# A change to a kernel

A Trainium2 kernel in Tile. Each change is traced through the code before it is run; then its result is given, and at the end why.

## The inputs

From the reference program:

~~~python
D_MODEL = 1024
BATCH = 1
SEQ = 2048
DEPTH = 1
N_META = 16
GRID_W = 64
HEAD_DIM = 64
N_Q_HEADS = 8
N_KV_HEADS = 2
GQA_GROUP = N_Q_HEADS // N_KV_HEADS
ATTN_WIDTH = N_Q_HEADS * HEAD_DIM
KV_WIDTH = N_KV_HEADS * HEAD_DIM
FOURIER_GROUPS = 8
FOURIER_GROUP_DIM = 64
FOURIER_WIDTH = FOURIER_GROUPS * FOURIER_GROUP_DIM
MIX_WIDTH = FOURIER_WIDTH + ATTN_WIDTH
IN_WIDTH = 2 * FOURIER_WIDTH + ATTN_WIDTH + 2 * KV_WIDTH + ATTN_WIDTH
SPLIT_POINTS = (FOURIER_WIDTH, 2 * FOURIER_WIDTH, 2 * FOURIER_WIDTH + ATTN_WIDTH,
                2 * FOURIER_WIDTH + ATTN_WIDTH + KV_WIDTH,
                2 * FOURIER_WIDTH + ATTN_WIDTH + 2 * KV_WIDTH)
Q_BLOCK = 128
ROPE_THETA = 10000.0
AXIS_ROT_DIM = HEAD_DIM // 2
AXIS_N_FREQ = AXIS_ROT_DIM // 2
EPS = 1e-6
CHUNK = 64
QBLK = 128
P_DIM = 256
MLA_HEADS = 8
Q_LORA = 256
KV_LORA = 128
NOPE_D = 64
ROPE_D = 32
V_D = 64
ML_HEADS = 4
ML_HD = 128
ML_W = ML_HEADS * ML_HD
CONV_K = 4
MIX_W = MLA_HEADS * V_D + ML_W
TOP_K = 2
def setup_inputs(seed=0):
    out = dict(first_inputs(seed))
    for name, value in second_inputs(seed + 1).items():
        if name != "x":
            out[name + "_2"] = value
    return out
def setup_inputs(seed=0):
    import zlib
    import numpy as np
    out = dict(_drawn_inputs(seed))
    spreads = {}
    factors = {'b_fmix': 3.063,
     'q_norm_g': 8.0,
     'k_norm_g': 8.0,
     'q_norm_g_2': 5.097,
     'kv_norm_g_2': 4.708,
     'b_igate_2': 64.0,
     'ml_skip_2': 12.637,
     'b_router_group_2': 55.755,
     'b_router_expert_2': 23.401,
     'norm_ple_g_2': 38.911,
     'conv_b_2': 6.967,
     'mh_norm_g_2': 6.497,
     'norm_ffn_g_2': 3.478}
    for name, (base, spread) in spreads.items():
        noise = np.random.default_rng([zlib.crc32(name.encode()), seed]).standard_normal(out[name].shape)
        drawn = base * np.exp(spread * noise) if base else spread * noise
        out[name] = __import__('jax').numpy.asarray(drawn.astype(out[name].dtype))
    for name, factor in factors.items():
        out[name] = (out[name] * factor).astype(out[name].dtype)
    return out
~~~

## The kernel

This version passes the check below. Parts that the changes do not touch are left out, as marked.

~~~python
import itertools
import math
from contextlib import ExitStack
import numpy as np
import concourse.bass as bass
import concourse.tile as tile
from concourse import mybir
from concourse.masks import make_identity
F32 = mybir.dt.float32
F32R = mybir.dt.float32r
BF = mybir.dt.bfloat16
I32 = mybir.dt.int32
AF = mybir.ActivationFunctionType
ALU = mybir.AluOpType
AX = mybir.AxisListType
PSUM = bass.MemoryType.PSUM
EPS = 1e-6
S = 2048
NM = 16
L = S + NM
D = 1024
class Env:
# ... lines 23 to 34 left out
    def scratch(self, name, shape):
        if name not in self.d:
            self.d[name] = self.nc.dram_tensor("scr_" + name, list(shape), F32, kind="Internal").ap()
        return self.d[name]
    def constants(self, pool):
# ... lines 40 to 44 left out
        self.ones = pool.tile([128, 64], F32, name="ones")
        nc.gpsimd.memset(self.ones, 1.0)
# ... lines 47 to 52 left out
def split(e, hi, lo, src, scale=None, eng=None):
    nc = e.nc
    if scale is None:
        nc.scalar.activation(hi, src, AF.Copy)
        (eng or nc.vector).tensor_tensor(lo, src, f32(hi), op=ALU.subtract)
    else:
        nc.scalar.activation(hi, src, AF.Copy, scale=scale)
# ... lines 60 to 65 left out
def rstd_pow(e, ssq, n):
    nc = e.nc
    nc.vector.tensor_scalar(ssq, ssq, 1.0 / n, EPS, op0=ALU.mult, op1=ALU.add)
    nc.gpsimd.tensor_tensor(ssq, ssq, e.mhalf[:ssq.shape[0], :ssq.shape[1]], op=ALU.pow)
def rstd(e, pool, ssq, n):
    nc = e.nc
    v = pool.tile(list(ssq.shape), F32, name="rs_v")
    r = pool.tile(list(ssq.shape), F32, name="rs_r")
    nc.vector.tensor_scalar(v, ssq, 1.0 / n, EPS, op0=ALU.mult, op1=ALU.add)
    nc.vector.reciprocal(ssq, v)
    nc.scalar.activation(r, ssq, AF.Sqrt)
    nc.vector.tensor_mul(v, v, r)
    nc.vector.tensor_mul(v, v, r)
    nc.vector.tensor_scalar(v, v, -0.5, 1.5, op0=ALU.mult, op1=ALU.add)
# ... lines 80 to 86 stand in the diff
POOL_Z = range(17)
def phase_a(e, beside):
    nc, tc, d = e.nc, e.tc, e.d
    FIN = e.scratch("FIN", [L, 512])
    FG = e.scratch("FG", [512, S])
    AG = e.scratch("AG", [512, S])
    QT = e.scratch("QT", [512, S])
    KT = e.scratch("KT", [128, L])
    V = e.scratch("V", [L, 128])
    w_in = d["w_in"][0]
    x = d["x"][0]
    with ExitStack() as st:
# ... lines 99 to 101 left out
        ld = pool("a_ld", 2)
# ... lines 103 to 106 left out
        ut.append(early.enter_context(e.pool("a_u1", 1)))
        wk = early.enter_context(e.pool("a_wk", 2))
# ... lines 109 to 115 left out
        chunks = [("fin", 0, 512), ("kv", 1536, 256), ("q", 1024, 512), ("fg", 512, 512), ("ag", 1792, 512)]
        U = {}
        pend = []
        budget = iter(range(HEAD))
        mhi = cst.tile([128, 8, 16], F32R, name="mhi")
        mlo = cst.tile([128, 8, 16], F32R, name="mlo")
        def prep(t):
            n = NM if t == 16 else 128
# ... lines 124 to 145 left out
        def qk_post(name, p, t, n, r0):
# ... lines 147 to 151 left out
            nc.vector.reduce_sum(ss[:n, :nh], sq[:n, :nh], axis=AX.X)
# ... lines 153 to 157 left out
            if t != 16:
                cs = ld.tile([128, 2, 64], F32, name="cs")
                nc.sync.dma_start(cs, d["rope1"][r0:r0 + 128])
                t1 = wk.tile([128, 8, 64], F32, name="t1", bufs=3)
                t2 = wk.tile([128, 8, 64], F32, name="t2", bufs=1)
                nc.vector.tensor_mul(t1[:, :nh], qn[:, :nh], cs[:, 0:1, :].to_broadcast([128, nh, 64]))
# ... lines 164 to 169 left out
                nc.vector.tensor_add(t1[:, :nh], t1[:, :nh], t2[:, :nh])
                src = t1
            pend.append((name, src, nh, n, r0))
        def qk_store():
            name, src, nh, n, r0 = pend.pop(0)
# ... lines 175 to 179 left out
            nc.scalar.activation(qt[:, :nh // 2, :n], pp[:, :nh // 2, :n], AF.Copy)
# ... lines 181 to 186 left out
        for half in range(2):
            toks = list(range(8 * half, 8 * half + 8)) + ([16] if half == 0 else [])
            for ci, (name, c0, cn) in enumerate(chunks):
                whi = wp.tile([128, 8, 512], F32R, name="whi")
                wlo = wp.tile([128, 8, 512], F32R, name="wlo")
                for k in range(8):
                    ws = ld.tile([128, 512], F32, name="ws", bufs=3)
                    nc.sync.dma_start(ws[:, :cn], w_in[k * 128:(k + 1) * 128, c0:c0 + cn])
                    split(e, whi[:, k, :cn], wlo[:, k, :cn], ws[:, :cn], gcol[:, k:k + 1])
                if name in ("fin", "kv", "q"):
                    for i, t in enumerate(toks):
                        n = NM if t == 16 else 128
# ... lines 199 to 213 left out
                        if name == "fin":
                            ev = ev_.tile([128, 512], F32, name="ev")
                            nc.vector.tensor_copy(ev[:n], p[:n])
                            l0 = 0 if t == 16 else NM + t * 128
                            nc.sync.dma_start(FIN[l0:l0 + n, :], ev[:n])
                            continue
                        if name == "kv":
                            vv = wk.tile([128, 128], F32, name="vv")
                            nc.scalar.activation(vv[:n], p[:n, 128:256], AF.Copy)
# ... lines 223 to 228 left out
                else:
                    dst = FG if name == "fg" else AG
                    for m in range(4):
                        for q in range(2 * half, 2 * half + 2):
                            if half == 0 and name == "ag" and q == 0:
# ... lines 234 to 247 left out
def rope1_table():
# ... lines 249 to 253 left out
    ang = np.concatenate([row[:, None] * fr, col[:, None] * fr], axis=-1)
    c, s = np.cos(ang.astype(np.float64)), np.sin(ang.astype(np.float64))
    t = np.stack([np.repeat(c, 2, axis=1), np.stack([-s, s], axis=-1).reshape(S, 64)], axis=1)
    return t.astype(np.float32)
def fourier_tables():
# ... lines 259 to 261 left out
    for a in range(24):
        for j in range(2):
            l = 2 * a + j + 48 * l2
            for k2 in range(22):
                ang = tau * ((k2 * l) % L) / L
# ... lines 267 to 278 left out
    nrm = 1.0 / math.sqrt(L * 64)
# ... lines 280 to 285 left out
def fourier(e, psum, side):
    nc, d = e.nc, e.d
    FIN = e.scratch("FIN", [L, 512])
# ... lines 289 to 291 left out
    with ExitStack() as st:
# ... lines 293 to 304 left out
        with e.pool("b_1", 2, side=side) as wk:
            m1 = wk.tile([86, 24, 88], F32, name="m1", bufs=1)
            nc.sync.dma_start(m1, d["dft1"])
            for a in range(24):
# ... lines 309 to 315 left out
                nc.scalar.activation(y, p[:88], AF.Copy)
# ... lines 317 to 324 left out
        wk = pool("b_2", 2)
        for c in range(4):
            fr = wk.tile([128, 2, 48, 43], F32, name="fr", bufs=1)
            y2 = wk.tile([96, 22, 128], F32, name="y2", bufs=1)
            nc.sync.dma_start(y2, YD.rearrange("k r c -> r k c")[:, :, c * 128:(c + 1) * 128])
            for k2 in range(22):
                nq = 2 if k2 == 0 else 4
                p = psum()[:, :192].rearrange("p (q k) -> p q k", q=4)
                nc.tensor.matmul(p[:, :nq, :], y2[:, k2], m2[:, :nq * 48], start=True, stop=True)
                nc.scalar.activation(fr[:, :, :, k2], p[:, 0:2, :], AF.Copy)
                if k2:
                    nc.vector.tensor_copy(fr[:, :, :, 43 - k2], p[:, 2:4, :])
# ... lines 337 to 343 stand in the diff
                    nc.tensor.matmul(p, ab[:, r, c, :], frf[:, r, NM + q * 512:NM + (q + 1) * 512], start=r == 0, stop=r == 1)
                o = wk.tile([128, 512], F32, name="o")
                nc.vector.scalar_tensor_tensor(o, p, bf[:, c:c + 1], fg, op0=ALU.add, op1=ALU.mult)
                nc.sync.dma_start(MIXT[c * 128:(c + 1) * 128, q * 512:(q + 1) * 512], o)
                yield
def phase_c(e, side):
    nc, tc, d = e.nc, e.tc, e.d
    AG = e.scratch("AG", [512, S])
    QT = e.scratch("QT", [512, S])
    KT = e.scratch("KT", [128, L])
    V = e.scratch("V", [L, 128])
# ... lines 355 to 360 stand in the diff
        near = lambda n, b, **k: st.enter_context(e.pool(n, b, side=other, **k))
        far = lambda n, b, **k: st.enter_context(e.pool(n, b, side=side, **k))
        qp = [far("c_q0", 1)]
        kp = [far("c_k0", 1)]
        ld = far("c_ld", 1)
        hd = far("c_hd", 3)
        pmx = far("c_pmx", 2, space=PSUM)
        K = {}
        Q = {}
        def load_kv(g):
            kh = kp[g].tile([128, L], F32R, name="kh")
            kl = kp[g].tile([65, L], F32R, name="kl")
            for half in range(2):
                kf = ld.tile([128, L // 2], F32, name="kf")
                c = slice(half * (L // 2), (half + 1) * (L // 2))
                for r in range(2):
                    nc.sync.dma_start(kf[r * 64:(r + 1) * 64], KT[g * 64:(g + 1) * 64, c])
                nc.scalar.activation(kh[:, c], kf, AF.Copy)
                nc.vector.tensor_sub(kl[0:64, c], kf[0:64], f32(kh[0:64, c]))
            nc.vector.tensor_copy(kl[64:65, :].rearrange("p (a b) -> p a b", b=48), e.ones[64:65, None, :48].to_broadcast([1, 43, 48]))
            vf = ld.tile([128, 17, 64], F32, name="vf")
            nc.sync.dma_start(vf[:, :16, :], V[:S, g * 64:(g + 1) * 64].rearrange("(t p) c -> p t c", p=128))
            nc.sync.dma_start(vf[:NM, 16, :], V[S:L, g * 64:(g + 1) * 64])
            vv = kp[g].tile([128, 17, 128], F32R, name="vv")
            for p, sl in ((128, slice(0, 16)), (NM, slice(16, 17))):
                split(e, vv[:p, sl, :64], vv[:p, sl, 64:], vf[:p, sl])
# ... lines 387 to 393 stand in the diff
            t2 = q.tile([65, QB], F32R, name="t2")
            nc.scalar.activation(t1[0:64], qf, AF.Copy)
            nc.scalar.activation(t2[0:64], qf, AF.Copy)
            nc.vector.tensor_sub(t1[64:128], qf, f32(t1[0:64]))
            ag = q.tile([64, QB], F32, name="ag")
# ... lines 399 to 414 stand in the diff
            nc.vector.reduce_max(m, mx, axis=AX.X)
            return m
        def max_turn(u, m):
            t2 = Q[u][1]
            p = pmx.tile([128, 512], F32, name="pmx")
            nc.tensor.transpose(p[:8, :128], m, e.ident)
            nm = hd.tile([8, 128], F32R, name="nm")
            nc.vector.tensor_scalar(nm, p[:8, :128], -1.0, None, op0=ALU.mult)
            nc.gpsimd.dma_start(t2[64:65, :].rearrange("p (a b) -> p a b", b=128), nm)
        NU = 8 * NB
# ... lines 425 to 431 stand in the diff
        yield
        qp.append(far("c_q1", 1))
        beside = fourier(e, lambda: pmx.tile([128, 512], F32, name="pmx"), side)
        kp.append(near("c_k1", 1))
        qp.append(near("c_q2", 1))
        wk = near("c_wk", 3)
        pss = near("c_ps", 2, space=PSUM)
        po = near("c_po", 2, space=PSUM)
        load_q(1)
        P, A, Z = {}, {}, {}
        def scores(u, i):
            kh, kl, vv = K[u // NB // 4]
            t1, t2, ag, mx = Q[u]
            k0, n = KTS[i]
            p = pss.tile([128, QB], F32, name="ps")
            for j in range(QB // 512):
                c = slice(j * 512, (j + 1) * 512)
# ... lines 449 to 455 stand in the diff
            ph = wk.tile([128, QB], F32R, name="ph", bufs=4)
            pl = wk.tile([128, QB], F32R, name="pl", bufs=4)
# ... lines 458 to 464 stand in the diff
            n = KTS[i][1]
            ph, pl = P.pop((u, i))
            if i == 0:
                A[u] = [po.tile([128, 512], F32, name="acc") for j in range(QB // 512)]
            for j in range(QB // 512):
                if j:
                    between()
                c = slice(j * 512, (j + 1) * 512)
                if i:
                    nc.tensor.matmul(A[u][j][:64], vv[:n, i, :64], pl[:n, c], start=False, stop=False)
                nc.tensor.matmul(A[u][j], vv[:n, i], ph[:n, c], start=i == 0, stop=i == 16)
                if i == 0:
                    nc.tensor.matmul(A[u][j][:64], vv[:n, i, :64], pl[:n, c], start=False, stop=False)
            if i == 16:
                finish(u)
        def finish(u):
            h, b = divmod(u, NB)
            ag = Q[u][2]
            z = Z.pop(u)
            o = wk.tile([64, QB], F32, name="o", bufs=OB)
            for j, acc in enumerate(A.pop(u)):
# ... lines 486 to 525 stand in the diff
                    next(beside, None)
        for n in range(len(steps) - LAG, len(steps)):
            values(*steps[n], lambda: None)
        for _ in beside:
            pass
def load_split(*args, **kw):
    g = split_steps(*args, **kw)
    w = next(g)
# ... lines 534 to 559 left out
def project_out(e, MIX, w, res, g, name, post, early):
    nc, tc, d = e.nc, e.tc, e.d
    with ExitStack() as st:
# ... lines 563 to 566 left out
        ld = pool("ld", 2)
# ... lines 568 to 572 left out
        def load(t):
            mf = ld.tile([128, 8, 128], F32, name="mf")
            nc.sync.dma_start(mf, MIX.rearrange("(k p) s -> p k s", p=128)[:, :, t * 128:(t + 1) * 128])
            M[t] = mf
        def halve(t):
            mh = mp[t > 0].tile([128, 8, 128], F32R, name="mh")
            ml = mp[t > 0].tile([128, 8, 128], F32R, name="ml")
            split(e, mh, ml, M.pop(t))
            return mh, ml
        W = []
        for j in range(2):
            W.append(load_split(e, wp, stage, w, 1024, 512, f"w{j}", c0=j * 512))
# ... lines 585 to 593 left out
        mp.append(pool("m1", 2))
# ... lines 595 to 598 left out
        nc.sync.dma_start(gb, bcast_row(g, 128, D))
        run = post(wk2, sm, pt, gb)
        for t in range(16):
# ... lines 602 to 611 left out
            y = y_.pop() if y_ else op.tile([128, D], F32, name="y")
# ... lines 613 to 631 left out
def phase_e(e, then):
# ... lines 633 to 642 left out
    with ExitStack() as st:
        pool = lambda n, b, **k: st.enter_context(e.pool(n, b, **k))
        cst = pool("e_cst", 1)
        ld = pool("e_ld", 3)
        ut = pool("e_ut", 2)
        wk = pool("e_wk", 2)
# ... lines 649 to 656 left out
        nc.sync.dma_start(gq[:, :256], bcast_row(d["q_norm_g_2"], 128, 256))
        nc.sync.dma_start(gq[:, 256:], bcast_row(d["kv_norm_g_2"], 128, 128))
# ... lines 659 to 661 left out
        for k in range(8):
            ws = ld.tile([128, 512], F32, name="ws")
# ... lines 664 to 667 left out
        fh, fl = load_split(e, wp, ld, w_in, 1024, 1024, "f", gcol, 416)
# ... lines 669 to 677 left out
        def prep(g):
            hi = ut.tile([128, 8, GB], F32R, name="uhi")
            lo = ut.tile([128, 8, GB], F32R, name="ulo")
            for i in range(GB // 128):
                t = g * (GB // 128) + i
                xt = ld.tile([128, D], F32, name="xt", bufs=2)
# ... lines 684 to 698 left out
        def tm_store():
            t, cn = pend.pop(0)
# ... lines 701 to 712 left out
        for g in range(NG):
# ... lines 714 to 717 left out
            hi, lo = U.pop(g)
            for i in range(GB // 128):
# ... lines 720 to 737 left out
                pend.append((t, cn))
# ... lines 739 to 744 left out
            for m in range(8):
# ... lines 746 to 750 left out
                if m < 4:
# ... lines 752 to 754 left out
                    for k in range(1, 4):
                        nc.vector.scalar_tensor_tensor(ev, xm[:, m, k:k + GB], taps[:, m, k:k + 1], ev, op0=ALU.mult, op1=ALU.add)
# ... lines 757 to 766 left out
def phase_r(e):
# ... lines 768 to 773 left out
    with tc.tile_pool(name="r", bufs=1) as sb:
# ... lines 775 to 782 left out
        nc.vector.tensor_scalar(n, a, 1.0 / (2 * math.pi), 12582912.0, op0=ALU.mult, op1=ALU.add)
        nc.vector.tensor_scalar(n, n, 12582912.0, None, op0=ALU.subtract)
        for c in (c1, c2, c3):
            nc.vector.scalar_tensor_tensor(a, n, -c, a, op0=ALU.mult, op1=ALU.add)
        o = sb.tile([128, 3, 256], F32, name="o")
        nc.vector.tensor_scalar(n, a, -1.0, math.pi, op0=ALU.mult, op1=ALU.add)
        nc.vector.tensor_tensor(o[:, 0], a, n, op=ALU.min)
        nc.vector.tensor_scalar(n, a, -1.0, -math.pi, op0=ALU.mult, op1=ALU.add)
# ... lines 791 to 794 left out
        nc.vector.tensor_scalar(a, a, math.pi / 2, None, op0=ALU.add)
# ... lines 796 to 799 left out
def phase_f(e, then):
# ... lines 801 to 812 left out
    with ExitStack() as st:
# ... lines 814 to 817 left out
        X = {}
        def load(g):
# ... lines 820 to 826 left out
            X[g] = xh, xl
# ... lines 828 to 851 left out
        xp.append(pool("f_x1", 1))
        ld = pool("f_ld", 2)
        wk = pool("f_wk", 2)
        ps = pool("f_ps", 6, space=PSUM)
        e.stage = ld
        for g in range(S // GB):
            c = slice(g * GB, (g + 1) * GB)
            cs = ld.tile([128, 2, GB], F32, name="cs")
            for i, T in enumerate((CT, ST)):
                nc.sync.dma_start(cs[:, i, :], bass.AP(tensor=T.tensor, offset=T.offset + g * GB, ap=[[0, 4], [S, 32], [1, GB]]))
            kr = ld.tile([64, GB], F32, name="kr")
            nc.sync.dma_start(kr, KRW[:, c])
            xh, xl = X.pop(g)
# ... lines 865 to 869 left out
            nc.gpsimd.tensor_tensor(ko[:, 0], ko[:, 0], ko[:, 1], op=ALU.add)
# ... lines 871 to 876 left out
            def put(o, p, i):
                if i % 2:
                    nc.scalar.activation(o, p, AF.Copy)
# ... lines 880 to 887 left out
            for m in range(2):
# ... lines 889 to 892 left out
                nc.gpsimd.tensor_tensor(r[:, m], r[:, m], t, op=ALU.add)
# ... lines 894 to 909 left out
def phase_g(e, then):
# ... lines 911 to 917 left out
    QB = 512
    NB = S // QB
    NU = 8 * NB
    NK = QB // 128
    RD2 = e.scratch("RD2", [NU, QB])
    SC = 1.0 / math.sqrt(96.0)
    with ExitStack() as st:
# ... lines 925 to 936 left out
        nc.vector.tensor_copy(kc[32:33, :].rearrange("p (a b) -> p a b", b=64), e.ones[32:33, None, :].to_broadcast([1, 32, 64]))
        K, Q, P, A = {}, {}, {}, {}
        KS = [[cst.tile([128, S], F32R, name=n + str(i)) for n in ("ka", "kb")] for i in range(2)]
        def load_k(h, c, ld):
            ka, kb = KS[h % 2]
            n = c.stop - c.start
            kf = ld.tile([128, 1024 if ld is not e.stage else QB], F32, name="kf")[:, :n]
            nc.sync.dma_start(kf[0:64], KNT[h * 64:(h + 1) * 64, c])
            if h == 0:
                for r in range(2):
                    nc.sync.dma_start(kf[64 + r * 32:96 + r * 32], KRT[:, c])
                nc.scalar.activation(ka[:, c], kf, AF.Copy)
                nc.vector.tensor_sub(kc[0:32, c], kf[64:96], f32(ka[64:96, c]))
                nc.gpsimd.dma_start(KS[1][0][64:128, c], ka[64:128, c])
            else:
                nc.scalar.activation(ka[0:64, c], kf[0:64], AF.Copy)
            nc.vector.tensor_sub(kb[64:128, c], kf[0:64], f32(ka[0:64, c]))
            nc.gpsimd.dma_start(kb[0:64, c], ka[0:64, c])
        def load_v(h, c, ld):
            if h not in K:
                vh = kp.tile([128, 16, 66], F32R, name="vh")
                vl = kp.tile([128, 16, 66], F32R, name="vl")
                nc.vector.tensor_copy(vh[:, :, 64:65], e.ones[:, None, :1].to_broadcast([128, 16, 1]))
# ... lines 960 to 963 left out
            vf = ld.tile([128, 16 if ld is not e.stage else NK, 64], F32, name="vf")[:, :n]
            nc.sync.dma_start(vf, V2[c.start * 128:c.stop * 128, h * 64:(h + 1) * 64].rearrange("(t p) c -> p t c", p=128))
            split(e, vh[:, c, :64], vl[:, c, :64], vf)
        def load_kv(h):
            for q in range(2):
                load_k(h, slice(q * 1024, (q + 1) * 1024), ld)
            load_v(h, slice(0, 16), ld)
        def load_q(u, ld):
            h, b = divmod(u, NB)
            c = slice(b * QB, (b + 1) * QB)
            qf = ld.tile([128, QB], F32, name="qf", bufs=2)
            nc.sync.dma_start(qf[0:64], QNT[h * 64:(h + 1) * 64, c])
            nc.sync.dma_start(qf[64:96], QRT[h * 32:(h + 1) * 32, c])
            t1 = qp.tile([128, QB], F32R, name="t1")
            t2 = qp.tile([128, QB], F32R, name="t2")
            t3 = qp.tile([33, QB], F32R, name="t3")
            nc.scalar.activation(t1[0:96], qf[0:96], AF.Copy)
            nc.scalar.activation(t2[64:128], qf[0:64], AF.Copy)
            nc.gpsimd.tensor_tensor(t2[0:64], qf[0:64], f32(t1[0:64]), op=ALU.subtract)
            nc.gpsimd.dma_start(t3[0:32], t1[64:96])
            nc.vector.tensor_sub(t1[96:128], qf[64:96], f32(t1[64:96]))
            Q[u] = (t1, t2, t3, sm.tile([128, NK, 4], F32, name="mx"))
        def load_first(b, ld):
            load_k(0, slice(b * QB, (b + 1) * QB), ld)
            load_q(b, ld)
            load_v(0, slice(b * NK, (b + 1) * NK), ld)
        for b in range(NB - 1):
# ... lines 991 to 993 left out
        wk = pool("g_wk", 6)
# ... lines 995 to 999 left out
        ld = top("g_ld", 1)
        def max_steps(u):
            b = u % NB
# ... lines 1003 to 1007 left out
        def max_step(u, s):
            i, k0, n, last = s
            ka = K[u // NB][0]
            t1, t2, t3, mx = Q[u]
            p = pmx.tile([128, 512], F32, name="pmx")
            nc.tensor.matmul(p[:, :n], t1[:, i * 128:(i + 1) * 128], ka[:, k0:k0 + n], start=True, stop=not last)
            if last:
                nc.tensor.matmul(p[:, n - 64:n], early, neg, start=False, stop=True)
            nc.vector.reduce_max(mx[:, i, k0 // 512:k0 // 512 + 1], p[:, :n], axis=AX.X)
        def max_done(u):
            t1, t2, t3, mx = Q[u]
            b = u % NB
            m = sm.tile([128, NK], F32, name="m")
            nc.vector.reduce_max(m, mx[:, :, :b + 1], axis=AX.X)
            return m
        def max_turn(u, m):
            t3 = Q[u][2]
            p = pmx.tile([128, 512], F32, name="pmx")
            nc.tensor.transpose(p[:NK, :128], m, e.ident)
            nm = sm.tile([NK, 128], F32R, name="nm")
            nc.vector.tensor_scalar(nm, p[:NK, :128], -1.0, None, op0=ALU.mult)
            nc.gpsimd.dma_start(t3[32:33, :].rearrange("p (a b) -> p a b", b=128), nm)
        def scores(u, i):
            ka, kb, vh, vl = K[u // NB]
            t1, t2, t3, mx = Q[u]
            c0 = first_col(u, i)
            k = slice(i * 128, (i + 1) * 128)
            diag = i * 128 >= (u % NB) * QB
            p = pss.tile([128, QB], F32, name="ps")
            nc.tensor.matmul(p[:, c0:], ka[:, k], t1[:, c0:], start=True, stop=False)
# ... lines 1038 to 1045 left out
            nc.scalar.activation(ph[:, c0:], pe[:, c0:], AF.Copy)
            (nc.gpsimd if i % 4 == 1 else nc.vector).tensor_tensor(pl[:, c0:], pe[:, c0:], f32(ph[:, c0:]), op=ALU.subtract)
            P[u, i] = (ph, pl)
        def first_col(u, i):
            return max(0, i * 128 - (u % NB) * QB)
        def nkt(u):
            return NK * (u % NB + 1)
        def values(u, i):
            ka, kb, vh, vl = K[u // NB]
            ph, pl = P.pop((u, i))
            if i == 0:
                A[u] = po.tile([65, QB], F32, name="acc")
            c0 = first_col(u, i)
            mm3(e, A[u][:, c0:], (vh[:, i, :65], vl[:, i, :65]), (ph[:, c0:], pl[:, c0:]), i == 0, i == nkt(u) - 1)
            if i == nkt(u) - 1:
                finish(u)
        def finish(u):
            h, b = divmod(u, NB)
            o = wk.tile([65, QB], F32, name="o", bufs=2)
            nc.scalar.activation(o, A.pop(u), AF.Copy)
            rr = sm.tile([16, QB // 16], F32, name="rr")
            nc.sync.dma_start(rr, o[64:65, :].rearrange("p (a b) -> p a b", a=16))
            nc.vector.reciprocal(rr, rr)
            nc.sync.dma_start(RD2[u].rearrange("(a b) -> a b", a=16), rr)
            rc = wk.tile([64, QB], F32, name="rc", bufs=1)
            nc.sync.dma_start(rc, bcast_row(RD2[u], 64, QB))
            nc.gpsimd.tensor_tensor(o[0:64], o[0:64], rc, op=ALU.mult)
            nc.sync.dma_start(MIX2[h * 64:(h + 1) * 64, b * QB:(b + 1) * QB], o[0:64])
        LAG = 4
        LEAD = 22
        REST = 20
        steps = [(u, i) for u in range(NU) for i in range(nkt(u))]
        queue = [(u, s) for u in range(NU) for s in max_steps(u)]
        beside = mlstm(e, top, lambda: pmx.tile([128, 512], F32, name="pmx"), len(steps) + LEAD - REST)
        turns = []
        def next_max(n):
            u, s = queue.pop(0)
            if u not in Q:
                if u // NB not in K:
                    load_kv(u // NB)
                load_q(u, ld)
            max_step(u, s)
            if not queue or queue[0][0] != u:
                turns.append((n + 2, u, max_done(u)))
        for n in range(-LEAD, len(steps) + LAG):
            if n == 6 - LEAD:
                load_first(NB - 1, ld)
            if 0 <= n < len(steps):
                scores(*steps[n])
            if 0 <= n - LAG:
                values(*steps[n - LAG])
            if queue:
                next_max(n)
            if turns and n >= turns[0][0]:
                max_turn(*turns.pop(0)[1:])
            if beside and next(beside, True):
                beside = None
            if not beside and not queue and not turns and then:
# ... lines 1104 to 1106 left out
CL = 128
NC = S // CL
def gates(e, pool):
# ... lines 1110 to 1117 left out
    fg = sb.tile([64, CL], F32, name="fg")
    gb = sb.tile([64, 2], F32, name="gb")
    nc.sync.dma_start(ig, GT[0:4].rearrange("h (c t) -> (h c) t", t=CL))
    nc.sync.dma_start(fg, GT[4:8].rearrange("h (c t) -> (h c) t", t=CL))
# ... lines 1122 to 1128 left out
    V.tensor_scalar(ig, ig, gb[:, 0:1], None, op0=ALU.add)
    V.tensor_scalar(fg, fg, gb[:, 1:2], None, op0=ALU.add)
    V.tensor_scalar(y, fg, -1.0, None, op0=ALU.mult)
    V.tensor_tensor(y, fg, y, op=ALU.min)
    nc.scalar.activation(a, y, AF.Exp)
    V.tensor_scalar(z, a, 2.0, None, op0=ALU.add)
    V.reciprocal(z, z)
    V.tensor_mul(z, z, a)
    V.tensor_mul(y, z, z)
    V.tensor_scalar(a, y, 1.0 / 17, 1.0 / 15, op0=ALU.mult, op1=ALU.add)
    for k in (13, 11, 9, 7, 5, 3, 1):
        V.tensor_mul(a, a, y)
        V.tensor_scalar(a, a, 1.0 / k, None, op0=ALU.add)
    V.scalar_tensor_tensor(a, a, -2.0, z, op0=ALU.mult, op1=ALU.mult)
    V.scalar_tensor_tensor(fg, fg, 0.0, a, op0=ALU.min, op1=ALU.add)
# ... lines 1144 to 1147 left out
    V.tensor_tensor_scan(b, one, fg, 0.0, op0=ALU.mult, op1=ALU.add)
    V.tensor_sub(a, ig, b)
    cm = sb.tile([64, CL], F32, name="cm")
    V.tensor_tensor_scan(cm, zero, a, -3e38, op0=ALU.add, op1=ALU.max)
# ... lines 1152 to 1157 left out
    V.tensor_tensor_scan(m4[:, 1:], r4[:, 0], r4[:, 1], 0.0, op0=ALU.max, op1=ALU.add)
# ... lines 1159 to 1179 left out
    nc.sync.dma_start(e.dcol, bcast_row(DC, 128, 64))
# ... lines 1181 to 1184 left out
def mlstm(e, pool, psum, steps):
# ... lines 1186 to 1195 left out
    wk = pool("h_wk", 2)
# ... lines 1197 to 1212 left out
    R = {}
# ... lines 1214 to 1225 left out
    def decay(x):
        ci, h0 = x
        xc, xm, negm, wint = R[x]
        nc.gpsimd.tensor_tensor(negm, negm, mask[:, None, :].to_broadcast([128, 2, CL]), op=ALU.add)
# ... lines 1230 to 1234 left out
    def project(x):
# ... lines 1236 to 1242 left out
        nc.scalar.activation(qs, p[:, 0], AF.Copy)
        ks = wk.tile([128, 2, CL], F32, name="ks")
        nc.scalar.activation(ks, p[:, 1], AF.Copy)
# ... lines 1246 to 1248 left out
    def turn(x):
# ... lines 1250 to 1258 left out
        nc.scalar.activation(v1[:, :, :128], p[:, 0], AF.Copy)
# ... lines 1260 to 1271 left out
    def combine(x):
# ... lines 1273 to 1285 left out
        V.reciprocal(den, den)
        R[x] = (xc, v1, kw, pn, den)
    def divide(x):
# ... lines 1289 to 1291 left out
        for i in range(2):
            nc.scalar.activation(hm[:, i], pn[:, i, :128], AF.Copy, scale=den[:, i:i + 1], accum_out=mu[:, i:i + 1])
        R[x] = (xc, v1, kw, hm, mu)
    def update(x):
        ci, h0 = x
        xc, v1, kw, hm, mu = R[x]
        if ci + 1 < NC:
# ... lines 1299 to 1301 left out
            for i in range(2):
                h = h0 + i
                V.scalar_tensor_tensor(state[h], state[h], e.dcol[:, h * NC + ci:h * NC + ci + 1], pu[:, i], op0=ALU.mult, op1=ALU.add)
        R[x] = (xc, hm, mu)
    def spread(x):
# ... lines 1307 to 1312 left out
        V.tensor_scalar(var, var, 1.0 / CL, EPS, op0=ALU.mult, op1=ALU.add)
        nc.gpsimd.tensor_tensor(var, var, e.mhalf[:, :2], op=ALU.pow)
        R[x] = (xc, hm, mu, var)
    def norm(x):
        ci, h0 = x
        xc, hm, mu, var = R[x]
        for i in range(2):
            V.tensor_scalar(hm[:, i], hm[:, i], mu[:, i:i + 1], var[:, i:i + 1], op0=ALU.add, op1=ALU.mult)
        zs = xp.tile([128, 2, CL], F32, name="zs", bufs=2)
        nc.sync.dma_start(zs, ZS[h0 * 128:(h0 + 2) * 128].rearrange("(h p) s -> p h s", p=128)[:, :, ci * CL:(ci + 1) * CL])
        R[x] = (xc, hm, zs)
    def gate(x):
        ci, h0 = x
        xc, hm, zs = R.pop(x)
# ... lines 1327 to 1330 left out
        for i in range(2):
            h = h0 + i
            nc.gpsimd.tensor_scalar(o[:, i], xc[:, i], taps[:, h, 1:2], None, op0=ALU.mult)
            V.scalar_tensor_tensor(o[:, i], p[:, 0, i], taps[:, h, 0:1], o[:, i], op0=ALU.mult, op1=ALU.add)
        nc.gpsimd.tensor_tensor(o, o, zs, op=ALU.mult)
        r = slice(512 + h0 * 128, 512 + (h0 + 2) * 128)
        nc.sync.dma_start(MIX2[r].rearrange("(h p) s -> p h s", p=128)[:, :, ci * CL:(ci + 1) * CL], o)
    stages = (load, decay, project, turn, weigh, combine, divide, update, spread, norm, gate)
    after = (0, 3, 6, 8, 10, 12, 13, 14, 15, 17, 19)
    items = [(ci, h0) for ci in range(NC) for h0 in (0, 2)]
    plan = {}
    for k, x in enumerate(items):
        for f, a in zip(stages, after):
            plan.setdefault(k * (steps - 21) // len(items) + a, []).append((f, x))
# ... lines 1345 to 1348 left out
def phase_i(e, route, then):
# ... lines 1350 to 1356 left out
    def post(wk, sm, pt, gb):
# ... lines 1358 to 1368 left out
        def turn(t):
            if t % 2 == 0:
                HT[0] = [wk.tile([128, 8, 256], F32R, name="hT" + n, bufs=1) for n in "hl"]
            h = HH.pop(t)
# ... lines 1373 to 1379 left out
        def logits(t):
# ... lines 1381 to 1388 left out
            nc.scalar.activation(lg, p[64:100], AF.Copy)
            V.scalar_tensor_tensor(lg, p[:36], rb, lg, op0=ALU.add, op1=ALU.add)
            nc.sync.dma_start(LG[:, t * 128:(t + 2) * 128], lg)
        def run(t, r, y):
# ... lines 1393 to 1401 left out
            if t > 0:
                turn(t - 1)
# ... lines 1404 to 1411 left out
def phase_j(e, keep):
# ... lines 1413 to 1426 left out
    with ExitStack() as st:
        pool = lambda n, b, **k: st.enter_context(e.pool(n, b, **k))
        sb = pool("j_sb", 1)
        wk = pool("j_wk", 4)
# ... lines 1431 to 1447 left out
        def first_max(x, n, name):
            m = f(name + "m", T)
            V.reduce_max(m, x, axis=AX.X)
# ... lines 1451 to 1456 left out
            V.tensor_reduce(i, q, axis=AX.X, op=ALU.min)
            V.tensor_scalar(i, i, float(n), None, op0=ALU.add)
# ... lines 1459 to 1468 left out
        for half in range(2):
# ... lines 1470 to 1483 left out
            V.reduce_sum(gs, gx, axis=AX.X)
            V.reciprocal(gs, gs)
# ... lines 1486 to 1494 left out
            V.scalar_tensor_tensor(ein, o1, -3e38, ein, op0=ALU.mult, op1=ALU.add)
# ... lines 1496 to 1500 left out
            V.tensor_scalar(m1, ex, 1.0, None, op0=ALU.add)
            V.reciprocal(m1, m1)
# ... lines 1503 to 1505 left out
            for s, i in enumerate((i1, i2)):
                V.scalar_tensor_tensor(e.eid[:, ht, s], gi, 8.0, i, op0=ALU.mult, op1=ALU.add)
# ... lines 1508 to 1523 left out
            V.reduce_sum(e.rank[:, ht], pr, axis=AX.X)
# ... lines 1525 to 1527 left out
            for n in range(2 * T):
                t, s = divmod(n, 2)
# ... lines 1530 to 1542 left out
def embed(e, tiles, side, late=None):
    nc, d = e.nc, e.d
    PP = e.scratch("PP", [S, D])
    with ExitStack() as st:
# ... lines 1547 to 1549 left out
        wk = pool("m_wk", 2)
        X = {}
        if late:
            wq, xq = late
            load = lambda t: X.__setitem__(t, xq[:, t - tiles.start])
        else:
            ld = pool("m_ld", 3)
            def load(t):
                X[t] = ld.tile([128, 256], F32, name="x")
                nc.sync.dma_start(X[t], d["p_2"][0, 0, t * 128:(t + 1) * 128, :])
# ... lines 1560 to 1573 left out
        def turn(t):
            x = X.pop(t)
# ... lines 1576 to 1582 left out
        x = turn(tiles[0])
        for t in tiles:
            if t + 3 in tiles:
                load(t + 3)
            (h, l), x = x, turn(t + 1) if t + 1 in tiles else None
            y = wk.tile([128, D], F32, name="y")
            for j in range(2):
# ... lines 1590 to 1593 left out
                nc.scalar.activation(y[:, o], q, AF.Copy)
            nc.sync.dma_start(PP[t * 128:(t + 1) * 128, :], y)
            yield
def list_indices(e, sb, v, tok, dst):
# ... lines 1598 to 1602 left out
    V.scalar_tensor_tensor(a, v[:, :, 0], 64.0, v[:, :, 1], op0=ALU.mult, op1=ALU.add)
    V.tensor_scalar(z, a, 0.0, 8192.0, op0=ALU.is_equal, op1=ALU.mult)
    V.tensor_scalar(a, a, -1.0, None, op0=ALU.add)
# ... lines 1606 to 1611 left out
def phase_k(e, last):
# ... lines 1613 to 1615 left out
    RG = next(last)
    with ExitStack() as st:
# ... lines 1618 to 1622 left out
        W, WD = ([[p.tile([128, k, c], F32R, name=n + h + str(i)) for h in "hl"] for i, p in enumerate(ps)]
                 for n, k, c, ps in (("g", 8, 512, slots), ("d", 2, 1024, slots[1:] * 2)))
        RD = [std.tile([128, 4, 512], F32, name=f"sd{i}") for i in range(2)]
# ... lines 1626 to 1629 left out
        py = pool("k_py", 2, space=PSUM)
# ... lines 1631 to 1654 left out
        def gather(tok, xr):
            nc.gpsimd.indirect_dma_start(out=xr, out_offset=None, in_=HF, in_offset=bass.IndirectOffsetOnAxis(ap=tok, axis=0))
        def scatter(y, dst):
            nc.gpsimd.indirect_dma_start(out=Y, out_offset=bass.IndirectOffsetOnAxis(ap=dst, axis=0), in_=y, in_offset=None,
                                         bounds_check=2 * S - 1, oob_is_err=False)
        def turn(xr, hi, lo):
# ... lines 1661 to 1668 left out
        def turn1(xr, x):
            turn(xr, lambda j: x[0][:, 4 * j:4 * j + 4], lambda j: x[1][:, 4 * j:4 * j + 4])
# ... lines 1671 to 1693 left out
        def hidden2(w, x2, i):
# ... lines 1695 to 1698 left out
            nc.scalar.activation(t, g[64:128], AF.Copy)
# ... lines 1700 to 1711 left out
        def out_b(w, a, dst):
            yp = py.tile([128, D], F32, name="py")
# ... lines 1714 to 1718 left out
            nc.scalar.activation(y[:, :512], yp[:, :512], AF.Copy)
# ... lines 1720 to 1728 left out
        def out2_b(w, a, dst):
            yp = py.tile([128, D], F32, name="py")
# ... lines 1731 to 1735 left out
            nc.scalar.activation(y, yp[64:128], AF.Copy)
# ... lines 1737 to 1742 left out
        for x in range(2):
            for i in range(2):
                load_in(x, RG[x], i)
            load_down(x, RD[x])
        all_of(split_in(W[0], RG[0], 2))
        all_of(split_down(WD[0], RD[0], 2))
        X, x2 = {0: tiles1()}, xp.tile([128, 8, 2, 2, 64], F32R, name="x2", bufs=1)
# ... lines 1750 to 1756 left out
        turn1(XR[0], X[0])
# ... lines 1758 to 1764 left out
        nc.vector.tensor_scalar(nf[:, :32], e.cnt[0:1, :], 63.0, None, op0=ALU.add)
        nc.vector.reduce_max(nf[:, 32:33], nf[:, :32], axis=AX.X)
        nc.vector.tensor_scalar(nf[:, 33:], e.cnt[0:1, :], 127.0, None, op0=ALU.add)
# ... lines 1768 to 1770 left out
        with tc.If(most > 1):
            with tc.For_i(0, 32) as x:
                n = nc.values_load(nb[0:1, bass.ds(x, 1)], min_val=0, max_val=17)
                with tc.For_i(1, n) as j:
# ... lines 1775 to 1778 left out
                    nc.vector.tensor_scalar(xj[:, 1:2], xj[:, 1:2], -128.0, -64.0, op0=ALU.mult, op1=ALU.add)
                    rj = sb.tile([128, 32], F32, name="rj")
                    nc.vector.tensor_scalar(rj, e.rank.rearrange("p t s -> p (t s)"), xj[:, 1:2], None, op0=ALU.add)
# ... lines 1782 to 1810 left out
        def block(x, second):
            y = (x + 1) % 2
            steps = split_in(W[y], RG[y], x + 3) if x < 31 else iter(())
            parts = lambda n: [next(steps, None) for _ in range(n)]
# ... lines 1815 to 1821 left out
            def beside(k):
                if k == TURN and x < 31:
                    turn1(XR[(x + 1) % 2], X[x + 1])
                    rows(x + 3)
                if k == OUT2 and second:
                    a2.append(out2_a(sg2))
# ... lines 1828 to 1831 left out
            hidden(W[x % 2], X[x], SG[x], beside)
# ... lines 1833 to 1835 left out
            if x < 31:
                all_of(split_down(WD[y], RD[y], x + 3))
# ... lines 1838 to 1841 left out
        for x in range(32):
            if x < 31:
                X[x + 1] = tiles1()
# ... lines 1845 to 1854 left out
def phase_l(e, tiles):
# ... lines 1856 to 1861 left out
    with ExitStack() as st:
# ... lines 1863 to 1876 left out
        nc.sync.dma_start(gb, bcast_row(d["final_norm_g_2"], 128, D))
# ... lines 1878 to 1888 left out
        ld = pool("l_ld", 2)
        wk = pool("l_wk", 2)
# ... lines 1891 to 1893 left out
        def head(t):
            r = slice(t * 128, (t + 1) * 128)
            x = XT.pop(t, None)
            if x is None:
                x = ld.tile([128, D], F32, name="x", bufs=4)
                (nc.gpsimd if t < 4 else nc.sync).dma_start(x, X2[r, :])
            yy = ld.tile([128, 2, D], F32, name="yy")
            for s in range(2):
                nc.gpsimd.dma_start(yy[:, s], Y.rearrange("(s two) c -> two s c", two=2)[s, r])
            for s in range(2):
                nc.vector.scalar_tensor_tensor(x, yy[:, s], wt[:, t, s:s + 1], x, op0=ALU.mult, op1=ALU.add)
# ... lines 1905 to 1909 left out
        def turn(t, j):
# ... lines 1911 to 1921 left out
        for j in range(2):
            turn(0, j)
        for t in range(16):
            r = slice(t * 128, (t + 1) * 128)
            hh, hl = HT.pop(t)
            x, rs = XT.pop(t)
            pp = ld.tile([128, D], F32, name="pp")
            (nc.gpsimd if t < 2 else nc.sync).dma_start(pp, PP[r, :])
            pg = pm.tile([128, D], F32, name="pg", bufs=2)
            for j in range(2):
                if t + 1 < 16:
                    turn(t + 1, j)
# ... lines 1934 to 2011 left out
~~~

## The check

Each version is built for the chip and then run in the instruction-level simulator with its race detector on. The run must end, and the outputs must be finite and agree with the reference within bounds. A version can fail by a data race, a semaphore race, a deadlock, NaN or inf, wrong values, a read of memory that it has not written, or a refusal by the build. The simulator fills memory that was never written with NaN and refuses most reads of bytes that still belong to an earlier tile. Tile gives a tile its slot at its first write; tiles of one tag take their slots in the order in which the code first writes them, while other ready work may be reordered; a deadlock over slots is found when the kernel is built.

## Change 1, to the kernel above

~~~diff
--- before.py
+++ after.py
@@ -80,7 +80,8 @@
     nc.vector.tensor_mul(ssq, r, v)
 def bcast_row(ap, p, n):
     return bass.AP(tensor=ap.tensor, offset=ap.offset, ap=[[0, p], [1, n]])
-HEAD = 42
+HEAD = 35
+LEAD = 4
 PEB = 3
 OB = 1
 POOL_L = ()
@@ -337,7 +338,7 @@
                 yield
             frf = fr.rearrange("p r a b -> p r (a b)")
             for q in range(4):
-                fg = wk.tile([128, 512], F32, name="fg")
+                fg = wk.tile([128, 512], F32, name="fg", bufs=1)
                 nc.sync.dma_start(fg, FG[c * 128:(c + 1) * 128, q * 512:(q + 1) * 512])
                 p = psum()
                 for r in range(2):
@@ -355,6 +356,7 @@
     MIXT = e.scratch("MIXT", [1024, S])
     QB = 1024
     NB = S // QB
+    RD = e.scratch("RD", [8 * NB, QB])
     KTS = [(i * 128, 128) for i in range(16)] + [(S, NM)]
     with ExitStack() as st:
         other = "left" if side == "right" else "right"
@@ -387,7 +389,7 @@
             K[g] = (kh, kl, vv)
         def load_q(u):
             h, b = divmod(u, NB)
-            qf = ld.tile([64, QB], F32, name="qf", bufs=2)
+            qf = ld.tile([64, QB], F32, name="qf")
             nc.sync.dma_start(qf, QT[h * 64:(h + 1) * 64, b * QB:(b + 1) * QB])
             q = qp[u % 3]
             t1 = q.tile([128, QB], F32R, name="t1")
@@ -399,16 +401,18 @@
             nc.sync.dma_start(ag, AG[h * 64:(h + 1) * 64, b * QB:(b + 1) * QB])
             Q[u] = (t1, t2, ag, hd.tile([128, 8, 5], F32, name="mx"))
         def max_step(u, s):
-            i, j = divmod(s, 5)
             kh = K[u // NB // 4][0]
             t1, t2, ag, mx = Q[u]
             p = pmx.tile([128, 512], F32, name="pmx")
-            if j < 4:
+            if s < 32:
+                i, j = divmod(s, 4)
                 nc.tensor.matmul(p, t1[:, i * 128:(i + 1) * 128], kh[:, j * 512:(j + 1) * 512], start=True, stop=True)
                 nc.vector.reduce_max(mx[:, i, j:j + 1], p, axis=AX.X)
             else:
-                nc.tensor.matmul(p[:, :NM], t1[:, i * 128:(i + 1) * 128], kh[:, S:L], start=True, stop=True)
-                nc.vector.reduce_max(mx[:, i, j:j + 1], p[:, :NM], axis=AX.X)
+                p = p[:, :8 * NM].rearrange("p (i n) -> p i n", i=8)
+                for i in range(8):
+                    nc.tensor.matmul(p[:, i], t1[:, i * 128:(i + 1) * 128], kh[:, S:L], start=True, stop=True)
+                nc.vector.reduce_max(mx[:, :, 4], p, axis=AX.X)
         def max_done(u):
             t1, t2, ag, mx = Q[u]
             m = hd.tile([128, 8], F32, name="m")
@@ -425,7 +429,7 @@
         load_kv(0)
         load_q(0)
         yield
-        for s in range(40):
+        for s in range(33):
             max_step(0, s)
             yield
         max_turn(0, max_done(0))
@@ -449,7 +453,8 @@
                 nc.tensor.matmul(p[:n, c], kh[:, k0:k0 + n], t1[:, c], start=True, stop=False)
                 nc.tensor.matmul(p[:n, c], kl[:, k0:k0 + n], t2[:, c], start=False, stop=True)
             if i == 0:
-                pe = Z[u] = wk.tile([128, QB], F32, name="z", bufs=2)
+                pe = wk.tile([128, QB], F32, name="z", bufs=2)
+                Z[u] = pe
             else:
                 pe = wk.tile([128, QB], F32, name="pe", bufs=PEB)
             nc.scalar.activation(pe[:n], p[:n], AF.Exp, scale=0.125)
@@ -458,7 +463,8 @@
             nc.scalar.activation(ph[:n], pe[:n], AF.Copy)
             (nc.gpsimd if i in POOL_L else nc.vector).tensor_tensor(pl[:n], pe[:n], f32(ph[:n]), op=ALU.subtract)
             if i:
-                (nc.gpsimd if i in POOL_Z else nc.vector).tensor_tensor(Z[u][:n], Z[u][:n], pe[:n], op=ALU.add)
+                z = Z[u][:n]
+                (nc.gpsimd if i in POOL_Z else nc.vector).tensor_tensor(z, z, pe[:n], op=ALU.add)
             P[u, i] = (ph, pl)
         def values(u, i, between):
             vv = K[u // NB // 4][2]
@@ -486,40 +492,43 @@
                 c = slice(j * 512, (j + 1) * 512)
                 nc.scalar.activation(o[:, c], acc[64:128], AF.Copy)
                 nc.vector.tensor_add(o[:, c], acc[:64], o[:, c])
+            rr = hd.tile([16, QB // 16], F32, name="rr", bufs=2)
+            zs = wk.tile([1, QB], F32, name="zs", bufs=1)
             for j in range(QB // 512):
                 c = slice(j * 512, (j + 1) * 512)
                 p = pmx.tile([128, 512], F32, name="pmx")
-                nc.tensor.matmul(p[:64], e.ones[:, :64], z[:, c], start=True, stop=True)
-                rc = wk.tile([64, 512], F32, name="rc", bufs=2)
-                nc.vector.reciprocal(rc, p[:64])
-                nc.gpsimd.tensor_tensor(ag[:, c], ag[:, c], rc, op=ALU.mult)
-            nc.gpsimd.tensor_tensor(o, o, ag, op=ALU.mult)
+                nc.tensor.matmul(p[:1], e.ones[:, :1], z[:, c], start=True, stop=True)
+                nc.scalar.activation(zs[:, c], p[:1], AF.Copy)
+            nc.sync.dma_start(rr, zs.rearrange("p (a b) -> p a b", a=16))
+            nc.vector.reciprocal(rr, rr)
+            nc.sync.dma_start(RD[u].rearrange("(a b) -> a b", a=16), rr)
+            rc = wk.tile([64, QB], F32, name="rc", bufs=1)
+            nc.sync.dma_start(rc, bcast_row(RD[u], 64, QB))
+            nc.gpsimd.tensor_tensor(rc, rc, ag, op=ALU.mult)
+            nc.gpsimd.tensor_tensor(o, o, rc, op=ALU.mult)
             nc.sync.dma_start(MIXT[512 + h * 64:512 + (h + 1) * 64, b * QB:(b + 1) * QB], o)
         LAG = 3
         steps = [(u, i) for u in range(NU) for i in range(17)]
-        todo = []
-        turn = None
-        def next_max(i):
-            nonlocal turn
-            if todo:
-                max_step(*todo.pop(0))
-                if not todo:
-                    turn = i + 1, u + 1, max_done(u + 1)
+        queue = [(u, s) for u in range(1, NU) for s in range(33)]
+        turns = []
+        def next_max(n):
+            if queue and 33 * NU - len(queue) < 33 * (n + LEAD) / 17 + 33:
+                u, s = queue.pop(0)
+                max_step(u, s)
+                if s == 32:
+                    turns.append((n + 1, u, max_done(u)))
         for n, (u, i) in enumerate(steps):
             if i == 8 and u + 2 < NU:
                 if (u + 2) // NB // 4 not in K:
                     load_kv((u + 2) // NB // 4)
                 load_q(u + 2)
-            if i == 0 and u + 1 < NU:
-                todo += [(u + 1, s) for s in range(40)]
             scores(u, i)
-            next_max(i)
+            next_max(n)
             if n >= LAG:
-                values(*steps[n - LAG], lambda: next_max(i))
-            if turn and i == turn[0]:
-                max_turn(*turn[1:])
-                turn = None
-            next_max(i)
+                values(*steps[n - LAG], lambda: next_max(n))
+            if turns and n >= turns[0][0]:
+                max_turn(*turns.pop(0)[1:])
+            next_max(n)
             if i >= 13 or i % 4 == 3:
                 next(beside, None)
                 if i >= 14:
~~~

### Trace

1. The hunks, in order.
- `HEAD` 42 to 35, new global `LEAD = 4`: count of `phase_c` prologue steps pulled in `phase_a`, and pacing.
- `fourier`: tag `fg` in `b_2` gets `bufs=1`.
- New DRAM scratch `RD`, [16, 1024].
- `load_q`: tag `qf` drops from 2 slots to the 1 of `c_ld`.
- `max_step`: 32 wide steps, then one step with eight matmuls into one `pmx` bank and one `reduce_max` into `mx[:, :, 4]`.
- Prologue runs 33 steps instead of 40.
- `scores`: `Z[u]` and `z` renamed, same tiles.
- `finish`: new `rr`, `zs`, one-row matmul, DMA chain through `RD`, `rc` [64, 1024] with one slot.
- Schedule: `queue`, `turns` and a paced `next_max(n)` replace `todo` and `turn`.

2. `HEAD`. The prologue yields once after the loads, once per step, and once after `max_turn`. That was 1 + 40 + 1 = 42 and is now 1 + 33 + 1 = 35, so the constant agrees. The lines that spend `budget` are left out. `phase_g` assigns its own local `LEAD = 22`, so the global reaches only `phase_c`.

3. `fg` and `qf` with one slot. `fg` is loaded and read by the `scalar_tensor_tensor` of the same q trip, and the `yield` comes after that read. The next load waits only on a reader already written. `qf` is read by two copies and one `tensor_sub` inside the same `load_q`, so its slot is free for the next call. Neither forms a cycle.

4. `max_step`, indices. s = 0 gives i 0, j 0. s = 17 gives i 4, j 1. s = 31 gives i 7, j 3, with `t1` columns 896:1024 and `kh` columns 1536:2048. These fill `mx[:, 0..7, 0..3]`. At s = 32, `p` is [128, 8, 16], 128 fp32 columns of one bank, and matmul i writes columns 16i to 16i+16.

5. Do eight `start=True` matmuls in one bank spoil each other? The Trainium skill, "PSUM — Partial Sum Buffer", states that the first-matmul flag clears written-bits over the bank and leaves the data, and that the danger is an open group whose next matmul then overwrites. Each matmul here has `start=True, stop=True`, so nothing accumulates. All use 128 rows, so there is a single row tile. The reduce reads exactly the 128 written columns and gives [128, 8], matching the stride-5 view `mx[:, :, 4]`. All 40 entries of `mx` are written before `max_done`.

6. Pacing. `NU` = 16, so 33·NU = 528, and `queue` starts at 15·33 = 495. With k items popped the test is 33 + k < 33(n+4)/17 + 33, that is k < 1.941(n+4). Calls per step are 2 for n < 3 and 3 afterwards, since `between()` fires once at j = 1.
- The limit at n = 0, 1, 2 is 7.8, 9.7, 11.6, and k reaches 2, 4, 6.
- For n = 3 to 8, k reaches 9, 12, 15, 18, 21, 24. At n = 8 the limit is 23.3 and k = 23 still passes.
- From there k = ceil(33(n+4)/17): n = 9 gives 26, n = 12 gives 32 (limit 31.06), n = 13 gives 33.

7. Is `Q[v]` present when its first step pops? Unit v's first item pops at k = 33(v−1), which needs n + 4 > 17(v−1), so n ≥ 17(v−1) − 3, which is i = 14 of unit v−2. `load_q(u + 2)` is written at i = 8 of that unit, six steps earlier. For v = 2 the pop is at n = 14 and the load at n = 8. `load_q(1)` precedes the loop. For v = 8, `load_kv(1)` stands beside `load_q(8)` at u = 6, i = 8. No lookup comes early.

8. Does `max_turn(v)` precede `scores(v, 0)`? The last item, k = 33v − 1, needs n + 4 > 17v − 0.515, so n = 17v − 4, i = 13 of unit v−1. The turn is queued for n + 1 and written at i = 14. `scores(v, 0)` reads `t2[64:65]` through `t2[:, c]` at n = 17v, three steps later. For v = 1 the numbers are 13, 14 and 17. For v = 15 they are 251, 252 and 255, the queue is then empty, and 272 steps remain sufficient. `turns` never holds more than one entry.

9. Slots under the earlier start. `qp[u % 3]` tiles for u+2 reuse those of u−1. Their last reader is `finish(u−1)`, written with `values(u−1, 16)` at i = 2 of unit u, before i = 8. `mx` of v is first written at i = 14 of unit v−2. The `mx` of v−1 had its last read in `max_done` at i = 13 of the same unit, so three slots are ample. `m` lives one step.

10. `pmx` with two slots is shared with `fourier`. Each `max_step`, `max_turn` and `finish` use has its reader written directly after the matmul. In `fourier` the printed yields follow the reads of `p`, so no tile stays open across a yield.

11. `finish`, the denominator. `e.ones[:, :1]` is [128, 1] fp32 and `z[:, c]` is [128, 512], so `p[:1]` holds the column sums. `z` has all 128 rows written at i = 0, where n = 128. The ScalarE copy reads only `p[:1]` and fills both halves of `zs` before the DMA reads it.

12. Is the DMA source `zs.rearrange("p (a b) -> p a b", a=16)` addressed correctly? The Trainium skill, "DMA: Bandwidth & Descriptors", warns that the partition comes from dim 0 alone and later dims step inside the row. Here dim 0 is the one partition, and the later dims cover 16 × 64 elements inside its 1024-element row. Element a·64 + b lands in `rr[a, b]`, returns to `RD[u][a·64 + b]`, and `bcast_row` repeats the source only. The order is preserved and the dtype is fp32 throughout, so the sync queue needs no cast.

13. Is the load from `RD[u]` ordered after the store? The same skill page states that a shared queue does not order two DMAs. The order must come from Tile's read-after-write tracking. `bcast_row` builds its pattern on `ap.tensor` with `ap.offset`, so it names the tensor and bytes that the store wrote. `Env.scratch` returns one cached tensor per name. Each row u is written once and read once. Whether the name `RD` occurs in left-out lines is not shown; `phase_g` uses `RD2`.

14. `rc` and `o` with one slot. `rc` is loaded, multiplied by `ag`, then read by `o = o * rc` on GpSimd, all in SBUF and on partitions 0 to 63. The value is o·ag/sum, as before. The removed block took away the in-place write to `ag` and its reciprocal from PSUM. `ag` is now only read, and its slot is released after the `rc` product. The next `finish` waits only on work already written.

15. Space per partition. `rc` was 2 × 2 KiB and is 1 × 4 KiB. `zs` adds 4 KiB and `rr` adds 2 × 256 B. `qf` saves 4 KiB and `fg` saves 2 KiB, a net saving of 1.5 KiB. By side, `c_wk` grows 4 KiB while the far pools shrink 5.5 KiB. The full total cannot be formed from the printed lines. PSUM pools are unchanged.

16. Weighing. No printed line gives a fault. The riskiest new access is the broadcast load of `RD[u]` after its store, closed by `bcast_row` keeping `ap.tensor` and `ap.offset`. The tightest timing is `max_turn`, closed by the test in `next_max`, which places it at i = 14. SBUF placement is the remaining uncertainty. The version is expected to pass.

Verdict before the run: it passes the check (chance of passing: 85 in 100).

### Result

The version passed the check.

## Why change 1 passed

A near version read memory that it had not written, or went out of bounds:

~~~text
RuntimeError: Attempt to read data for sbuf tensor t2_4419 (id: 589) accessed memory that's potentially conflicting with
  - uhi_365 (line 138, 
~~~

From that version to this one:

~~~diff
--- before.py
+++ after.py
@@ -82,5 +82,5 @@
     return bass.AP(tensor=ap.tensor, offset=ap.offset, ap=[[0, p], [1, n]])
 HEAD = 35
-MAX3 = (1,)
+LEAD = 4
 PEB = 3
 OB = 1
@@ -510,12 +510,12 @@
         LAG = 3
         steps = [(u, i) for u in range(NU) for i in range(17)]
-        todo = []
-        turn = None
-        def next_max(i):
-            nonlocal turn
-            if todo:
-                max_step(*todo.pop(0))
-                if not todo:
-                    turn = i + 1, u + 1, max_done(u + 1)
+        queue = [(u, s) for u in range(1, NU) for s in range(33)]
+        turns = []
+        def next_max(n):
+            if queue and 33 * NU - len(queue) < 33 * (n + LEAD) / 17 + 33:
+                u, s = queue.pop(0)
+                max_step(u, s)
+                if s == 32:
+                    turns.append((n + 1, u, max_done(u)))
         for n, (u, i) in enumerate(steps):
             if i == 8 and u + 2 < NU:
@@ -523,14 +523,11 @@
                     load_kv((u + 2) // NB // 4)
                 load_q(u + 2)
-            if i == 0 and u + 1 < NU:
-                todo += [(u + 1, s) for s in range(33)]
             scores(u, i)
-            next_max(i)
+            next_max(n)
             if n >= LAG:
-                values(*steps[n - LAG], lambda: next_max(i) if i in MAX3 else None)
-            if turn and i == turn[0]:
-                max_turn(*turn[1:])
-                turn = None
-            next_max(i)
+                values(*steps[n - LAG], lambda: next_max(n))
+            if turns and n >= turns[0][0]:
+                max_turn(*turns.pop(0)[1:])
+            next_max(n)
             if i >= 13 or i % 4 == 3:
                 next(beside, None)
~~~

The tightest place is row 64 of `t2`. `load_q` writes only `t2[0:64]`, and `scores` reads `t2[:, c]`, all 65 rows. Row 64 is written only by the DMA in `max_turn`. The rule comes from the code and the message: `max_turn(v)` must be written before `scores(v, 0)`, or the read meets an earlier tile's bytes.

Here the test `33 * (n + LEAD) / 17 + 33` pops unit v's last step at n = 17v − 4. `n >= turns[0][0]` then fires at 17v − 3, three steps before n = 17v.

The near version popped two steps per i, and a third only for `i in MAX3`, inside `values`. For u = 0, `n >= LAG` fails at i = 1, so that third call is lost. Pop 33 fell at i = 16 and set `turn[0]` to 17, which `i == turn[0]` never meets. `max_turn(1)` was never written. For later u, pop 33 fell at i = 15 and the turn at 16.

The message names `t2` against `uhi` but not the unit. It is likely unit 1's tile in `c_q1`. The kernel before the change had the same `==` test, protected by three pops a step from n = 3: pop 40 at i = 14, turn 15. The chip was not run.

The trace in hindsight. Step 8 decided it: the last pop at n = 17v − 4, the turn at i = 14, `scores(v, 0)` at 17v. The counts of steps 6 and 7 that support it recompute.

Step 16 ranked the `RD[u]` load as the riskiest access, while the near version's fault lay in the `max_turn` timing, which step 16 named as the tightest.

Steps 2 (`budget`), 10 (the yields in `fourier`), 13 (the name `RD`, Tile's tracking through DRAM) and 15 (pool sides, total space) rested partly on left-out lines. The result settles that the build found space and that the race detector accepted the `RD` chain, in the simulator only.

To carry over. When a change re-paces a queue of deferred steps, count the pops for the first unit separately, because calls under `n >= LAG` are missing there. Then check that the trigger for the final write can still be met before the first reader is written.
